# A change to a kernel

A Trainium2 kernel in Tile. Each change is traced through the code before it is run; then its result is given, and at the end why.

## The inputs

From the reference program:

~~~python
D_MODEL = 2048
BATCH = 1
SEQ = 256
DEPTH = 1
GDN_HEADS = 8
GDN_DK = D_MODEL // 16
GDN_DV = D_MODEL // GDN_HEADS
GDN_QK = GDN_HEADS * GDN_DK
GDN_V = GDN_HEADS * GDN_DV
CONV_WIDTH = 4
RET_HEADS = 8
RET_DK = D_MODEL // 16
RET_DV = D_MODEL // RET_HEADS
RET_QK = RET_HEADS * RET_DK
RET_V = RET_HEADS * RET_DV
ROPE_BASE = 10000.0
CHUNK = 64
D_FF = ((8 * D_MODEL // 3 + 255) // 256) * 256
EPS = 1e-6
IN_SPLITS = (2 * GDN_QK + GDN_V, GDN_V, GDN_HEADS, GDN_HEADS,
             RET_QK, RET_QK, RET_V, RET_V, D_MODEL, D_MODEL)
N_IN = sum(IN_SPLITS)
kernel_name = "hybrid_gdn_retention_gated_merge"
_drawn_inputs = setup_inputs
def setup_inputs(seed: int = 0) -> dict:
    key = jax.random.key(seed)
    ks = jax.random.split(key, 16)
    f32 = jnp.float32
    x = jax.random.normal(ks[0], (BATCH, SEQ, D_MODEL), f32)
    norm1_w = 1.0 + 0.02 * jax.random.normal(ks[1], (DEPTH, D_MODEL), f32)
    w_in = jax.random.normal(ks[2], (DEPTH, D_MODEL, N_IN), f32) * D_MODEL ** -0.5
    conv_w = jax.random.normal(ks[3], (DEPTH, CONV_WIDTH, 2 * GDN_QK + GDN_V), f32) * CONV_WIDTH ** -0.5
    a_log = jnp.log(jax.random.uniform(ks[4], (DEPTH, GDN_HEADS), f32, 1.0, 16.0))
    dt = jnp.exp(jax.random.uniform(ks[5], (DEPTH, GDN_HEADS), f32, float(np.log(1e-3)), float(np.log(1e-1))))
    dt_bias = dt + jnp.log(-jnp.expm1(-dt))
    gdn_norm_w = 1.0 + 0.02 * jax.random.normal(ks[6], (DEPTH, GDN_DV), f32)
    ret_norm_w = 1.0 + 0.02 * jax.random.normal(ks[7], (DEPTH, RET_V), f32)
    w_out = jax.random.normal(ks[8], (DEPTH, D_MODEL, D_MODEL), f32) * D_MODEL ** -0.5
    norm2_w = 1.0 + 0.02 * jax.random.normal(ks[9], (DEPTH, D_MODEL), f32)
    w_gate = jax.random.normal(ks[10], (DEPTH, D_MODEL, D_FF), f32) * D_MODEL ** -0.5
    w_up = jax.random.normal(ks[11], (DEPTH, D_MODEL, D_FF), f32) * D_MODEL ** -0.5
    w_down = jax.random.normal(ks[12], (DEPTH, D_FF, D_MODEL), f32) * D_FF ** -0.5
    norm_f_w = 1.0 + 0.02 * jax.random.normal(ks[13], (D_MODEL,), f32)
    return {"x": x, "norm1_w": norm1_w, "w_in": w_in, "conv_w": conv_w, "a_log": a_log,
            "dt_bias": dt_bias, "gdn_norm_w": gdn_norm_w, "ret_norm_w": ret_norm_w,
            "w_out": w_out, "norm2_w": norm2_w, "w_gate": w_gate, "w_up": w_up,
            "w_down": w_down, "norm_f_w": norm_f_w}
def setup_inputs(seed=0):
    import zlib
    import numpy as np
    out = dict(_drawn_inputs(seed))
    spreads = {}
    factors = {'norm1_w': 3.097,
     'gdn_norm_w': 26.863,
     'ret_norm_w': 26.787,
     'norm2_w': 12.971,
     'norm_f_w': 7.703}
    for name, (base, spread) in spreads.items():
        noise = np.random.default_rng([zlib.crc32(name.encode()), seed]).standard_normal(out[name].shape)
        drawn = base * np.exp(spread * noise) if base else spread * noise
        out[name] = __import__('jax').numpy.asarray(drawn.astype(out[name].dtype))
    for name, factor in factors.items():
        out[name] = (out[name] * factor).astype(out[name].dtype)
    return out
~~~

## The kernel

This version passes the check below. Parts that the changes do not touch are left out, as marked.

~~~python
from contextlib import ExitStack
import concourse.bass as bass
import concourse.tile as tile
from concourse import mybir
from concourse._compat import with_exitstack
F32 = mybir.dt.float32
F32R = mybir.dt.float32r
AF = mybir.ActivationFunctionType
ALU = mybir.AluOpType
P = 128
D = 2048
KT = D // P
S = 256
NC = S // P
EPS = 1e-6
DK = 128
NBLK = 4
PAIR = 0
NWARM = 10
HOLD, SUMS_AT = 2, 14
EARLY = 28
Q2 = 2
W_AT0, W_AT, W_TR0, W_TR = 6, 1, 5, 1
PAUSE_M, PAUSE_P = 2, 2
SP_BEFORE, SP_AFTER = 2, 1
SBLK = [(), (2, 3), (2, 3), (3,)]
SPOS = [(), ((7, 7), (16, 8)), ((6, 9), (15, 9)), ((10, 14),)]
SIDE = [(b, i) for b in range(NBLK) for i in SBLK[b]]
MAIN = [(b, i) for b in range(NBLK) for i in range(5) if i not in SBLK[b]]
MAN0 = 30
DLY, STEP = 1, 2
PARTS = [(0, 3), (3, 6), (6, 9), (9, 11)]
PLAIN = [0, 2, 5, 8, 10]
NGRP = 11
STD = [4 * g + i for g in PLAIN for i in range(4)]
SGRP = [4 * g for g in range(NGRP) if g not in PLAIN]
ROW = [([("group", 0), ("group", 2)], [1]), ([("down", 0), ("group", 5)], [3, 4]), ([("down", 1), ("group", 8)], [6, 7]),
       ([("down", 2, (0, 1, 2)), ("group", 10), ("down", 2, (3,))], [9]), ([("down", 3)], [])]
WBUFS = dict(raw=3, hi=2, lo=2)
T1B, T2B = 6, 2
AHEAD, AHEAD2, FETCH = 1, 2, 1
C_ID, C_U, C_L = 0, 128, 256
C_IC = 384
C_MK = C_IC + 32
C_COS = C_MK + 5 * 32
C_SIN = C_COS + S
C_END = C_SIN + S
# ... lines 48 to 52 left out
):
    nc = tc.nc
    V, A_, PE, G = nc.vector, nc.scalar, nc.tensor, nc.gpsimd
    PSUM = bass.MemoryType.PSUM
    con = ctx.enter_context(tc.tile_pool(name="con", bufs=1))
    wts = ctx.enter_context(tc.tile_pool(name="wts", bufs=2))
    act = ctx.enter_context(tc.tile_pool(name="act", bufs=1))
    pp = ctx.enter_context(tc.tile_pool(name="pp", bufs=2, space=PSUM))
    mx = ctx.enter_context(tc.tile_pool(name="mx", bufs=2, space=PSUM))
    sp = ctx.enter_context(tc.tile_pool(name="sp", bufs=4, space=PSUM))
    turns_of = {"unit": 0, "mix": 0}
    sp_free = []
    def ps_sums(name):
        return sp.tile([P, 512], F32, tag="sp", name=name)
    def ps_turn(who, pools, name):
        turns_of[who] += 1
        tag, pool = pools[turns_of[who] % len(pools)]
        return pool.tile([P, 512], F32, tag=tag, name=name)
    def sums_away():
        return unit[0] >= len(sp_free) or sp_free[unit[0]]
    def ps_mix(name):
        if first[0] and unit[0] < EARLY:
            return ps_turn("mix", [("mx", mx), ("pp", pp)], name)
        return ps_turn("mix", [("mx", mx), ("sp", sp)] if sums_away() else [("mx", mx)], name)
    def ps_unit(name):
        if not first[0]:
            return ps_turn("unit", [("pp", pp), ("mx", mx)], name)
        if unit[0] < EARLY:
            return ps_turn("unit", [("sp", sp)], name)
        return ps_turn("unit", [("pp", pp), ("sp", sp)] if sums_away() else [("pp", pp)], name)
    def find_free():
        pair = [u[1] == PAIR for u in units]
        sp_free[:] = [not any(pair[max(0, i - SP_AFTER):i + SP_BEFORE]) for i in range(len(units))]
        busy = [i for i, p in enumerate(pair) if p]
        for i in busy:
            if i + 1 < len(units) and any(pair[i + 1:i + 8]):
                for k in range(i, i + 8):
                    sp_free[min(k, len(units) - 1)] = False
# ... lines 91 to 97 left out
    def wtile(tag, name, dt=F32R):
        bufs = WBUFS[tag]
        if tag in more:
            pool, n = more[tag]
            n[0] += 1
            if n[0] % (bufs + 1) == 0:
                return pool.tile([P, 2048], dt, tag=tag, name=f"{tag}_{name}")
        return wts.tile([P, 2048], dt, tag=tag, name=f"{tag}_{name}", bufs=bufs)
# ... lines 106 to 108 left out
        src, n, name, _ = units[i]
# ... lines 110 to 124 left out
    def split_part(i, r):
        _, n, name, _ = units[i]
        if len(parts) == i:
            parts.append((wtile("hi", name), wtile("lo", name)))
        hi, lo = parts[i]
        w = fetched[i][:, 256:2048] if n == PAIR else fetched[i]
        ia = A_.activation(hi[:, r], w[:, r], AF.Copy)
        iv = V.tensor_tensor(out=lo[:, r], in0=w[:, r], in1=hi[:, r].bitcast(F32), op=ALU.subtract)
        split_ins[i] = ia.ins, iv.ins
    def load_next(pieces=1):
        i = len(loaded)
        if len(fetched) == i:
            fetch_next(pieces)
        if len(parts) == i:
            split_part(i, slice(0, 1792 if units[i][1] == PAIR else units[i][1]))
        loaded.append(parts[i])
    def fetch_pair(src, raw):
        rv = raw.rearrange("p (s n) -> p s n", s=8)
        nc.sync.dma_start(raw[:, 0:1024], src)
        V.tensor_tensor(out=rv[:, 4:6], in0=rv[:, 0:1].to_broadcast([P, 2, 256]), in1=rv[:, 1:3], op=ALU.subtract)
        V.tensor_tensor(out=rv[:, 6], in0=rv[:, 2], in1=rv[:, 4], op=ALU.subtract)
        V.tensor_tensor(out=rv[:, 7], in0=rv[:, 3], in1=rv[:, 6], op=ALU.subtract)
    def after(n, fn):
        events.setdefault(done[0] + n, []).append(fn)
    def chain(gen):
        def step():
            try:
                next(gen)
            except StopIteration:
                return
            after(1, step)
        step()
    def run_units(upto=None):
        while unit[0] < (len(units) if upto is None else upto):
            i = unit[0]
            ahead = i + 1 + (AHEAD if first[0] else AHEAD2)
            while len(fetched) < min(len(units), ahead + FETCH):
                fetch_next()
            while len(loaded) < min(len(units), ahead):
                load_next()
            hi, lo = loaded[i]
            loaded[i] = fetched[i] = parts[i] = None
            unit[0] += 1
            done[0] += 1 if units[i][1] != PAIR or not first[0] else 0
            units[i][3](hi, lo)
            for fn in events.pop(done[0], []):
                fn()
    def flush():
        while events:
            done[0] += 1
            for fn in events.pop(done[0], []):
                fn()
    def feature_major(src, nk, a, name, evac, joined=False):
        o = []
        def begin():
            o.append(ps_unit(f"ps_{name}")[:, :2 * S if joined else S])
        def products(hi, lo, k0, k1):
            for k in range(k0, k1):
                w = hi[:, k * P:(k + 1) * P]
                if joined:
                    PE.matmul(o[0], w, flat(a(k)), start=(k == 0), stop=(k == nk - 1), skip_group_check=True)
                    continue
                PE.matmul(o[0], w, a(k)[:, 0], start=(k == 0), stop=False)
                PE.matmul(o[0], w, a(k)[:, 1], start=False, stop=False)
            for k in range(k0, k1):
                PE.matmul(o[0][:, :S], lo[:, k * P:(k + 1) * P], a(k)[:, 0], start=False, stop=(k == nk - 1),
                          skip_group_check=joined)
        def compute(hi, lo):
            begin()
            g = nk if unit[0] != 3 or not first[0] else nk // Q2
            for k in range(0, nk, g):
                products(hi, lo, k, k + g)
            evac(o[0])
        compute.steps = begin, products, lambda: evac(o[0])
        units.append((src, nk * P, name, compute))
    def start_pair(before):
        c = [units[i][3].steps for i in range(2)]
        for i in range(2):
            fetched.append(wtile("raw", units[i][2], F32))
            parts.append((wtile("hi", units[i][2]), wtile("lo", units[i][2])))
            loaded.append(parts[i])
        for q in range(4):
            before(q)
            r = slice(512 * q, 512 * q + 512)
            for i in range(2):
                nc.sync.dma_start(fetched[i][:, r], units[i][0][:, r])
                split_part(i, r)
        def both(*_):
            for begin, _, _ in c:
                begin()
            for q in range(4):
                for i in range(2):
                    c[i][1](*w[i], 4 * q, 4 * q + 4)
            for _, _, end in c:
                end()
        w = parts[:2]
        units[0] = units[0][:3] + (lambda hi, lo: None,)
        units[1] = units[1][:3] + (both,)
    def flat(t):
        return t.rearrange("p a b -> p (a b)")
    def token_major(src, uh, ul, name, evac, bank):
        pst = []
        def part(kg):
            def compute(hi, lo):
                if kg == 0:
                    pst.extend(bank(f"ps_{name}_{c}") for c in range(NC))
                for c in range(NC):
                    for j in range(4):
                        k = kg * 4 + j
                        w = hi[:, j * 512:(j + 1) * 512]
                        PE.matmul(pst[c], uh[:, k, c * P:(c + 1) * P], w, start=(k == 0), stop=False)
                        PE.matmul(pst[c], ul[:, k, c * P:(c + 1) * P], w, start=False, stop=False)
                for c in range(NC):
                    for j in range(4):
                        k = kg * 4 + j
                        PE.matmul(pst[c], uh[:, k, c * P:(c + 1) * P], lo[:, j * 512:(j + 1) * 512],
                                  start=False, stop=(k == KT - 1))
                if kg == 3:
                    evac(pst)
            return compute
        for kg in range(4):
            units.append((src[kg], 2048, f"{name}_{kg}", part(kg)))
    def token_major_tiles(src, operand, groups, name, evac, bank, by_chunk=False):
        pst = []
        def part(i, g):
            def compute(hi, lo):
                uh, ul = operand(g)
                last = i == len(groups) - 1
                if i == 0:
                    pst.extend(bank(f"ps_{name}_{c}") for c in range(NC))
                def products(c, w, x, start, stop):
                    w = w.rearrange("p (f k n) -> p k f n", f=4, k=4)
                    for k in range(4):
                        for q, u in enumerate(x):
                            PE.matmul(pst[c], u[:, k, c * P:(c + 1) * P], w[:, k],
                                      start=(start and k == 0 and q == 0), stop=(stop and k == 3))
                for c in range(NC):
                    products(c, hi, (uh, ul), i == 0, False)
                    if by_chunk and last:
                        products(c, lo, (uh,), False, True)
                        evac(c, pst[c])
                if by_chunk and last:
                    return
                for c in range(NC):
                    products(c, lo, (uh,), False, last)
                if last:
                    for c in range(NC):
                        evac(c, pst[c])
            return compute
        for i, g in enumerate(groups):
            units.append((src(g).rearrange("f p n -> p f n"), 2048, f"{name}_{i}", part(i, g)))
    def strassen(src, x, zt, name, then, before=None):
        ah, al, sh, sl = x
        T = []
        def lhs(h):
            def a(j, k, c):
                return (ah if h else al)[:, 2 * j + k, c * P:(c + 1) * P]
            def m(j, i):
                return (sh if h else sl)[:, j, i]
            return (
                (lambda j: a(j, 0, 0), 0, 2, 0),
                (lambda j: a(j, 1, 0), 2, 0, 0),
                (lambda j: a(j, 1, 1), 6, 1, 0),
                (lambda j: m(j, 0), 3, 3, 0),
                (lambda j: m(j, 1), 5, 0, 1),
                (lambda j: m(j, 2), 4, 2, 1),
                (lambda j: m(j, 3), 1, 1, 1),
            )
        def part(j):
            def compute(hi, lo):
                if j == 0:
                    T.extend(ps_sums(f"pst_{name}_{i}") for i in range(4))
                for w, h in ((hi, True), (hi, False), (lo, True)):
                    for op, slot, bank, half in lhs(h):
                        PE.matmul(T[bank][:, half * S:(half + 1) * S], op(j), w[:, slot * 256:(slot + 1) * 256],
                                  start=(j == 0 and w is hi and h and half == 0),
                                  stop=(j == KT // 2 - 1 and w is lo), skip_group_check=True)
                if j == KT // 2 - 1:
                    if before:
                        before()
                    finish()
            return compute
        def two(t):
            return t.rearrange("p (a b) -> p a b", a=2)
        def finish():
            Z, s1 = zt(name)
            A_.activation(s1, T[2][:, 0:S], AF.Copy)
            V.tensor_tensor(out=Z[:, 0:2], in0=two(T[0]), in1=s1.unsqueeze(1).to_broadcast([P, 2, S]), op=ALU.add)
            V.tensor_tensor(out=Z[:, 2], in0=T[2][:, S:], in1=Z[:, 1], op=ALU.add)
            V.tensor_tensor(out=Z[:, 3:5], in0=T[3][:, 0:S].unsqueeze(1).to_broadcast([P, 2, S]), in1=Z[:, 1:3],
                            op=ALU.add)
            V.tensor_tensor(out=Z[:, 2:4], in0=two(T[1]), in1=Z[:, 2:4], op=ALU.add)
            then((Z[:, 0:4:3], Z[:, 2:5:2]))
        return [(src[j], PAIR, f"{name}_{j}", part(j)) for j in range(KT // 2)]
    def token_sums(hw, sm, shq, slq):
        A = hw.rearrange("p (a b) t -> p a b t", a=2)
        a11, a21, a12, a22 = A[:, :, 0, 0:P], A[:, :, 0, P:S], A[:, :, 1, 0:P], A[:, :, 1, P:S]
        V.tensor_tensor(out=sm[:, :, 0], in0=a21, in1=a22, op=ALU.add)
        V.tensor_tensor(out=sm[:, :, 2], in0=a21, in1=a11, op=ALU.subtract)
        V.tensor_tensor(out=sm[:, :, 1], in0=sm[:, :, 0], in1=a11, op=ALU.subtract)
        V.tensor_tensor(out=sm[:, :, 3], in0=a12, in1=sm[:, :, 1], op=ALU.subtract)
        def fl4(t):
            return t.rearrange("p a b t -> p (a b t)")
        A_.activation(fl4(shq), fl4(sm), AF.Copy)
        V.tensor_tensor(out=fl4(slq), in0=fl4(sm), in1=fl4(shq).bitcast(F32), op=ALU.subtract)
    def spread(main, other, lead=1, tail=0):
        out, k = [], 0
        span = max(len(main) - lead - tail, 1)
        for i, u in enumerate(main):
            out.append(u)
            upto = min(len(other), max(0, (i + 1 - lead) * len(other) // span)) if i + 1 > lead else 0
            while k < upto:
                out.append(other[k])
                k += 1
        return out + other[k:]
    w1s = con.tile([P, KT], F32, name="w1s")
    cs = con.tile([P, C_END], F32, name="cs")
    ident = cs[:, C_ID:C_ID + P]
    uincl = cs[:, C_U:C_U + P]
    lstr = cs[:, C_L:C_L + P]
    ones = con.tile([P, P], F32, name="ones")
    V.memset(ones, 1.0)
    wz = wts.tile([P, 2048], F32R, tag="lo", name="wz", bufs=WBUFS["lo"])
    V.memset(wz[:, 0:512].bitcast(F32), 0.0)
    A_.activation(wz[:, 512:1024], wz[:, 0:512].bitcast(F32), AF.Copy)
    pz = ps_mix("pz")
    for i in range(NWARM):
        PE.matmul(pz, wz[:, 512:640], wz[:, 512:1024], start=True, stop=True)
    mhalf = con.tile([P, 16], F32, name="mhalf")
    V.memset(mhalf, -0.5)
    cosr = cs[:, C_COS:C_COS + S]
    sinr = cs[:, C_SIN:C_SIN + S]
    def rms_scale(ss, r, name):
        t = con.tile([P, NC], F32, tag="rms_t", name=f"rms_{name}")
        V.tensor_scalar(out=t, in0=ss, scalar1=1.0 / D, scalar2=EPS, op0=ALU.mult, op1=ALU.add)
        G.tensor_tensor(out=r, in0=t, in1=mhalf[:, :NC], op=ALU.pow)
        pb = ps_mix(f"rb_{name}")
        dg = con.tile([P, NC, P], F32, tag="rms_d", name=f"dg_{name}")
        for c in range(NC):
            V.tensor_scalar(out=dg[:, c], in0=ident, scalar1=r[:, c:c + 1], scalar2=None, op0=ALU.mult)
            PE.matmul(pb[:, c * P:(c + 1) * P], ones, dg[:, c], start=True, stop=True)
        return pb
    u2 = act.tile([P, KT, 2, S], F32R, tag="a0", name="u2")
    uh, ul = u2[:, :, 0], u2[:, :, 1]
    xs = act.tile([P, KT, S], F32, tag="a2", name="xs")
    xq = act.tile([P, KT, S], F32, tag="a3", name="xq")
    mm = {}
    mix = tc.tile_pool(name="mix", bufs=1)
    mixp = mix.__enter__()
    def t1(name, n=S):
        return mixp.tile([P, 260], F32, tag="t1", name=name, bufs=T1B)[:, :n]
    def t2(name):
        return mixp.tile([P, 512], F32, tag="t2", name=name, bufs=T2B)
    def mt(shape, tag, name, dt=F32):
        return mixp.tile(shape, dt, tag=tag, name=name)
    rstd_t = mixp.tile([P, NC], F32, name="rstd_t")
    rstd_b = mixp.tile([P, S], F32, name="rstd_b")
    Ei = mixp.tile([P, NBLK, 4, P], F32, name="Ei")
    usl = mixp.tile([P, KT // 2, 4, P], F32R, name="usl")
    beta = mixp.tile([P, NC, 8], F32, name="beta")
    eg = mixp.tile([P, NC, 8], F32, name="eg")
    neg = mixp.tile([P, NC, 8], F32, name="neg")
    el = mixp.tile([P, NC, 8], F32, name="el")
    cvw = mixp.tile([P, 32, 4], F32, name="cvw")
    gws = mixp.tile([P, S], F32, name="gws")
    def halves(t):
        return t.rearrange("p (a b) -> p a b", a=2)
    def z_tiles(name):
        return mt([P, 5, S], "Z", f"Z_{name}"), t1(f"s1_{name}")
    def v4(ps, n=P):
        return ps[:, :4 * n].rearrange("p (a b) -> p a b", a=4)
    def cb4(off, n):
        return cs[:, off:off + n].unsqueeze(1).to_broadcast([P, 4, n])
    def conv_unit(b, i, name, dst, then):
        def evac(o):
            if done[0] <= HOLD + 1:
                after(HOLD + 1 - done[0], lambda: finish(o))
            else:
                finish(o)
        def finish(o):
            cl = t1(f"cl_{name}")
            A_.activation(cl, o[:, S:], AF.Copy)
            after(1, lambda: taps(o, cl))
# ... lines 408 to 422 left out
    def new_parts(i):
        mm[i] = act.tile([P, KT // 2, 2, S], F32R, tag=f"a{2 + i}", name=f"m{i}")
    def merged_parts(b, j):
        k = 4 * (b % 2) + 2 * j
        return mm[b // 2][:, k:k + 2, 0], mm[b // 2][:, k:k + 2, 1]
    def split_rest():
        new_parts(1)
        if "wait" in mm:
            for j in range(2):
                hv, lv = merged_parts(2, j)
                w = halves(mm["wait"][:, 512 * j:512 * j + 512])
                A_.activation(hv, w, AF.Copy)
                V.tensor_tensor(out=lv, in0=w, in1=hv.bitcast(F32), op=ALU.subtract)
    def sums_of_u():
        mm["ush"] = act.tile([P, KT // 2, 4, P], F32R, tag="a3", name="ush")
        for q in range(4):
            sa, sv = split_ins[unit[0]]
            with tc.issue_after(sa), tc.issue_after(sv):
                hw = mt([P, 5, S], "Z", f"hw_{q}")[:, 0:4]
                for j in range(4):
                    A_.activation(hw[:, j], xs[:, 4 * q + j], AF.Copy, scale=w1s[:, 4 * q + j:4 * q + j + 1])
                sm = mt([P, NC, 512], "oa", f"sm_{q}").rearrange("p a (b t) -> p a b t", b=4)
                r = slice(2 * q, 2 * q + 2)
                token_sums(hw, sm, mm["ush"][:, r], usl[:, r])
            yield
    class LateSums:
        def __getitem__(self, r):
            return mm["ush"][r]
    def block(b):
        hs = slice(2 * b, 2 * b + 2)
        T = {}
# ... lines 454 to 467 left out
        def prefetch():
            queue = nc.sync if b == 0 else nc.scalar
            T["sc"] = mt([P, 2, 3 * P], "sc", f"sc_{b}")
            queue.dma_start(T["sc"], dmat[b])
            T["rws"] = mt([P, 512], "rws", f"rws_{b}")
            queue.dma_start(T["rws"], rnw[:, b * 512:(b + 1) * 512])
        def head_dst(kind, h):
            def dst():
                if h == 0:
                    T[kind] = mt([P, 2, S], kind + "T", f"{kind}T_{b}")
                return T[kind][:, h]
            return dst
        def head_then(nxt=None, wait=1):
            def then(d):
                if nxt:
                    after(wait, nxt)
            return then
        def triangle():
# ... lines 486 to 533 left out
            MT = T["MT"] = mt([P, 4, P], "MT", f"MT_{b}")
# ... lines 535 to 537 left out
            Q = mt([P, 4, 32], "Pc", f"Q_{b}")
# ... lines 539 to 550 left out
            R = mt([P, 4, 32], "R", f"R_{b}")
            RT = mt([P, 4, 32], "RT", f"RT_{b}")
# ... lines 553 to 577 left out
            def two(name, lhs, rhs):
                ps = ps_mix(f"{name}_{b}")
                for h in range(2):
                    PE.matmul(ps[:, h * S:(h + 1) * S], lhs(h), rhs(h), start=True, stop=True)
                return ps
# ... lines 583 to 616 left out
            V.tensor_scalar(out=rqs, in0=T["rq"], scalar1=DK ** -0.5, scalar2=None, op0=ALU.mult)
# ... lines 618 to 645 left out
        def v_then(h, d):
            def then(vt):
                T[f"vt{h}{d}"] = vt
                if d == 1:
                    after(2 if b == 0 and h == 0 else 1, lambda: v_tokens(h))
            return then
# ... lines 652 to 665 left out
        def rot_evac(i):
            def evac(ps):
                o = t1(f"ro_{b}_{i}")
                A_.activation(o, ps[:, S:], AF.Copy)
                after(1, lambda: turn(ps, o))
            def turn(ps, o):
                V.tensor_tensor(out=o, in0=ps[:, :S], in1=o, op=ALU.add)
                if i == 0:
                    T["rot"] = mt([P, 4, S], "rv", f"rot_{b}")
                ra = t1(f"ra_{b}_{i}")
                rb_ = t1(f"rb_{b}_{i}")
                V.tensor_tensor(out=ra, in0=o, in1=cosr, op=ALU.mult)
                V.tensor_tensor(out=rb_[0:64], in0=o[64:128], in1=sinr[64:128], op=ALU.mult)
                V.tensor_tensor(out=rb_[64:128], in0=o[0:64], in1=sinr[0:64], op=ALU.mult)
                V.tensor_tensor(out=T["rot"][:, i], in0=ra, in1=rb_, op=ALU.add)
                if i == 3:
                    after(1, scores)
            return evac
        def scores():
            rot = T["rot"]
            sc = T["sc"]
            for h in range(2):
                ps = ps_mix(f"psc_{b}_{h}")
                PE.matmul(ps[:, 0:S], rot[:, h, 0:P], rot[:, 2 + h], start=True, stop=True)
                PE.matmul(ps[:, S:S + P], rot[:, h, P:S], rot[:, 2 + h, P:S], start=True, stop=True)
                V.tensor_tensor(out=sc[:, h], in0=ps[:, 0:3 * P], in1=sc[:, h], op=ALU.mult)
        def rv_evac(pst):
            vr = T["vr"] = mt([P, NC, 512], "rv", f"vr_{b}")
            for c in range(NC):
                A_.activation(halves(vr[:, c]), pst[c], AF.Copy, scale=rstd_t[:, c:c + 1])
            after(1, retention)
# ... lines 697 to 727 left out
        def gate_evac(i, which, silu):
            def evac(pst):
                if which + "_done" not in T:
                    after(1, lambda: evac(pst))
                    return
                left[0] -= 1
                if left[0] == 0 and b == NBLK - 1:
                    with tc.high_priority(offset=100):
                        run(pst)
                else:
                    run(pst)
            def run(pst):
                o = T[which]
                for c in range(NC):
# ... lines 742 to 749 left out
                        mm["last"] = V.tensor_tensor(out=halves(T["oa"][:, c]), in0=halves(T["oa"][:, c]),
                                                     in1=halves(T["ob"][:, c]), op=ALU.add).ins
# ... lines 752 to 759 left out
        def merge(j):
# ... lines 761 to 769 left out
            if b // 2 not in mm:
                if j == 0:
                    mm["wait"] = flat(mt([P, 5, S], "Z", "wait"))
                A_.activation(mm["wait"][:, 512 * j:512 * j + 512], ps, AF.Copy)
                return
            hv, lv = merged_parts(b, j)
# ... lines 776 to 791 left out
        for i, evac in enumerate(evacs):
# ... lines 793 to 817 left out
    def x_part(q):
        r = slice(4 * q, 4 * q + 4)
        nc.sync.dma_start(xs[:, r], xT[:, r])
        for k in range(4 * q, 4 * q + 4):
            A_.activation(uh[:, k], xs[:, k], AF.Copy, scale=w1s[:, k:k + 1])
            V.scalar_tensor_tensor(out=ul[:, k], in0=xs[:, k], scalar=w1s[:, k:k + 1],
                                   in1=uh[:, k].bitcast(F32), op0=ALU.mult, op1=ALU.subtract)
# ... lines 825 to 836 left out
    def squares():
        with tc.issue_after(split_ins[HOLD][0]):
            for q in range(4):
                r = slice(4 * q, 4 * q + 4)
                A_.activation(flat(xq[:, r]), flat(xs[:, r]), AF.Square)
        with tc.issue_after(split_ins[HOLD][1]):
            n = KT // 2
            while n >= 1:
                V.tensor_tensor(out=xq[:, 0:n], in0=xq[:, 0:n], in1=xq[:, n:2 * n], op=ALU.add)
                n //= 2
    def input_norm():
        sx = xq[:, 0]
        pss = ps_mix("ss_n1")
        for c in range(NC):
            PE.matmul(pss[:, c:c + 1], sx[:, c * P:(c + 1) * P], ones[:, 0:1], start=True, stop=True)
        rb = rms_scale(pss[:, :NC], rstd_t, "n1")
        V.tensor_copy(rstd_b, rb[:, :S])
        V.tensor_tensor(out=cosr, in0=cosr, in1=rstd_b, op=ALU.mult)
        V.tensor_tensor(out=sinr, in0=sinr, in1=rstd_b, op=ALU.mult)
    def decay():
        V.tensor_tensor(out=wabs, in0=wabs, in1=w1s.unsqueeze(2).to_broadcast([P, KT, 32]), op=ALU.mult)
# ... lines 858 to 863 left out
        yield
        pab = ps_mix("pab")
        for c in range(NC):
            PE.matmul(pab[:, c * 16:(c + 1) * 16], abT[:, c * P:(c + 1) * P], cs[:, C_IC:C_IC + 16],
                      start=True, stop=True)
        ab = mt([P, NC, 16], "ab", "ab")
        for c in range(NC):
            V.tensor_scalar(out=ab[:, c], in0=pab[:, c * 16:(c + 1) * 16], scalar1=rstd_t[:, c:c + 1],
                            scalar2=None, op0=ALU.mult)
        av = mt([P, NC, 8], "av", "av")
        V.tensor_tensor(out=av, in0=ab[:, :, 8:16], in1=dt8.unsqueeze(1).to_broadcast([P, NC, 8]), op=ALU.add)
        A_.activation(beta, ab[:, :, 0:8], AF.Sigmoid)
        ea = mt([P, 8], "ea", "ea")
# ... lines 877 to 879 left out
        tex = mt([P, NC, 8], "tex", "tex")
        A_.activation(tex, tabs, AF.Exp, scale=-1.0)
        tln = mt([P, NC, 8], "tln", "tln")
        A_.activation(tln, tex, AF.Ln, bias=1.0)
        sp = mt([P, NC, 8], "sp", "sp")
        gt = mt([P, NC, 8], "gt", "gt")
        V.scalar_tensor_tensor(out=sp, in0=av, scalar=0.0, in1=tln, op0=ALU.max, op1=ALU.add)
        V.scalar_tensor_tensor(out=gt, in0=sp, scalar=-1.0, in1=ea.unsqueeze(1).to_broadcast([P, NC, 8]),
                               op0=ALU.mult, op1=ALU.mult)
        gflat = gt.rearrange("p c h -> p (c h)")
        yield
        pe_ = ps_mix("pe")
        PE.matmul(pe_[:, 0:16], uincl, gflat, start=True, stop=True)
        PE.matmul(pe_[:, 16:32], lstr, gflat, start=True, stop=True)
        A_.activation(eg.rearrange("p c h -> p (c h)"), pe_[:, 0:16], AF.Exp)
        A_.activation(el.rearrange("p c h -> p (c h)"), pe_[:, 16:32], AF.Exp)
        V.tensor_scalar(out=neg, in0=eg, scalar1=-1.0, scalar2=None, op0=ALU.mult)
        for b in range(NBLK):
            pd = ps_mix(f"pd_{b}")
            lg = v4(t2(f"lg_{b}"))
            for p in range(4):
                c, h = p // 2, 2 * b + p % 2
                V.tensor_scalar(out=lg[:, p], in0=lstr, scalar1=gt[:, c, h:h + 1], scalar2=None, op0=ALU.mult)
                PE.matmul(pd[:, p * P:(p + 1) * P], lg[:, p], uincl, start=True, stop=True)
            A_.activation(flat(Ei[:, b]), pd, AF.Exp)
            V.tensor_tensor(out=Ei[:, b], in0=Ei[:, b], in1=uincl.unsqueeze(1).to_broadcast([P, 4, P]), op=ALU.mult)
    events.setdefault(SUMS_AT, []).append(lambda: chain(sums_of_u()))
    events.setdefault(HOLD + 1, []).insert(0, squares)
    events.setdefault(HOLD + 1, []).insert(1, lambda: (input_norm(), after(1, lambda: chain(decay()))))
    run_units()
    flush()
    mix.__exit__(None, None, None)
    units.clear()
    loaded.clear()
    fetched.clear()
    parts.clear()
    events.clear()
    done[0] = unit[0] = 0
    first[0] = False
    with tc.tile_pool(name="ffn", bufs=1) as ffn:
        for tag in WBUFS:
            more[tag] = ffn, [0]
        hT = ffn.tile([P, 24, S], F32, tag="f", name="hT")
        for q in range(2):
            nc.scalar.dma_start(hT[:, 8 * q:8 * q + 8], xT[:, 8 * q:8 * q + 8])
        w2s = ffn.tile([P, KT], F32, name="w2s")
        nc.scalar.dma_start(w2s, w2)
        wfs = ffn.tile([P, KT], F32, name="wfs")
        nc.scalar.dma_start(wfs, wf)
        h2 = act.tile([P, KT, 2, S], F32R, tag="a0", name="h2")
        hh, hl = h2[:, :, 0], h2[:, :, 1]
        sh = act.tile([P, KT // 2, 4, P], F32R, tag="a2", name="sh")
        sl = act.tile([P, KT // 2, 4, P], F32R, tag="a3", name="sl")
        y = ffn.tile([P, NC, D], F32, name="y")
        rt2 = ffn.tile([P, NC], F32, name="rt2")
        sq = [ffn.tile([P, NC, 4], F32, name=f"sq{i}") for i in range(2)]
        def two(t):
            return t.rearrange("p (a b) -> p a b", a=2)
        def square(i, c, q, src):
            junk = ffn.tile([P, 512], F32, tag="jk", name=f"jk{i}_{c}_{q}")
            A_.activation(junk, src, AF.Square, accum_out=sq[i][:, c, q:q + 1])
        def rstd(i, r, cs_):
            n = f"{i}_{cs_.start}"
            w = cs_.stop - cs_.start
            t = ffn.tile([P, NC], F32, tag="rq", name=f"rq{n}", bufs=2)[:, :w]
            V.tensor_reduce(out=t, in_=sq[i][:, cs_], axis=mybir.AxisListType.X, op=ALU.add)
            V.tensor_scalar(out=t, in0=t, scalar1=1.0 / D, scalar2=EPS, op0=ALU.mult, op1=ALU.add)
            G.tensor_tensor(out=r[:, cs_], in0=t, in1=mhalf[:, :w], op=ALU.pow)
        def wo_evac(f):
            def evac(o):
                for i in range(2):
                    V.tensor_tensor(out=hT[:, f], in0=o[:, i * S:(i + 1) * S], in1=hT[:, f], op=ALU.add)
                A_.activation(hh[:, f], hT[:, f], AF.Copy, scale=w2s[:, f:f + 1])
                V.scalar_tensor_tensor(out=hl[:, f], in0=hT[:, f], scalar=w2s[:, f:f + 1], in1=hh[:, f].bitcast(F32),
                                       op0=ALU.mult, op1=ALU.subtract)
                if f % 4 == 3:
                    after(1, lambda: turn_h(f // 4))
                    after(2 if f == KT - 1 else 1, lambda: sums_of_h(f // 4))
            return evac
        def turn_h(q):
            for c in range(NC):
                ps = ps_mix(f"py_{q}_{c}")
                for j in range(4):
                    PE.transpose(out=ps[:, j * P:(j + 1) * P], in_=hT[:, 4 * q + j, c * P:(c + 1) * P], identity=ident)
                A_.activation(y[:, c, 512 * q:512 * q + 512], ps, AF.Copy)
                square(0, c, q, ps)
            if q == 3:
                after(1, lambda: rstd(0, rt2, slice(0, NC)))
        def sums_of_h(q):
            hw = ffn.tile([P, 5, S], F32, tag="Z", name=f"hw{q}")[:, 0:4]
            for j in range(4):
                A_.activation(hw[:, j], hT[:, 4 * q + j], AF.Copy, scale=w2s[:, 4 * q + j:4 * q + j + 1])
            sm = ffn.tile([P, 2, 4, P], F32, tag="sg", name=f"sm{q}", bufs=2)
            r = slice(2 * q, 2 * q + 2)
            token_sums(hw, sm, sh[:, r], sl[:, r])
        def z_tiles(name):
            return ffn.tile([P, 5, S], F32, tag="Z", name=f"Z_{name}"), \
                ffn.tile([P, S], F32, tag="s1", name=f"s1_{name}")
        fhl = {}
        downs, turns, turned = [0], [], []
        part_of = {g: pi for pi, (g0, g1) in enumerate(PARTS) for g in range(g0, g1)}
        last = len(PARTS) - 1
        def get_f(pi):
            if pi not in fhl:
                if pi == last:
                    t = act.tile([P, 16, S], F32R, tag="a3", name=f"f{pi}")
                else:
                    t = ffn.tile([P, 24, S], F32R, tag="f", name=f"f{pi}")
                n = 4 * (PARTS[pi][1] - PARTS[pi][0])
                fhl[pi] = t[:, :n], t[:, n:2 * n]
            return fhl[pi]
        def may_turn(g):
            pi = part_of[g]
            return sides_left[0] == 0 if pi == last else downs[0] >= pi
        def run_turns():
            for g, fn in list(turns):
                if may_turn(g):
                    turns.remove((g, fn))
                    after(1, fn)
        def group(g):
            H = {}
            def gate(c, z):
                if c == 0:
                    H["sg"] = ffn.tile([P, 4, S], F32, tag="sg", name=f"sg_g{g}", bufs=2)
                v = H["sg"][:, 2 * c:2 * c + 2]
                A_.activation(v, z, AF.Silu, scale=rt2[:, c:c + 1])
            def up(c, z):
                v = H["sg"][:, 2 * c:2 * c + 2]
                V.scalar_tensor_tensor(out=v, in0=z, scalar=rt2[:, c:c + 1], in1=v, op0=ALU.mult, op1=ALU.mult)
                if c == NC - 1:
                    if may_turn(g):
                        after(1, turn)
                    else:
                        turns.append((g, turn))
            def turn():
                fh, fl = get_f(part_of[g])
                sg = H["sg"].rearrange("p a b -> p (a b)")
                for m in range(2):
                    ps = ps_unit(f"ptr_g{g}_{m}")
                    for i in range(2):
                        f = (2 * m + i) * P
                        for c in range(NC):
                            PE.transpose(out=ps[:, i * S + c * P:i * S + (c + 1) * P],
                                         in_=sg[:, 2 * c * S + f:2 * c * S + f + P], identity=ident)
                    j = 4 * (g - PARTS[part_of[g]][0]) + 2 * m
                    A_.activation(flat(fh[:, j:j + 2]), ps, AF.Copy)
                    V.tensor_tensor(out=flat(fl[:, j:j + 2]), in0=ps, in1=flat(fh[:, j:j + 2]).bitcast(F32),
                                    op=ALU.subtract)
                turned.append(g)
            return gate, up
        def plain_group(g):
            i = 4 * PLAIN.index(g)
            for w, n, fn in zip((wgate, wup), "gu", group(g)):
                token_major_tiles(lambda q, w=w: w[i:i + 4, :, 512 * q:512 * q + 512],
                                  lambda q: (hh[:, 4 * q:4 * q + 4], hl[:, 4 * q:4 * q + 4]), range(4), f"w{n}{g}",
                                  lambda c, ps, fn=fn: after(1 + c, lambda: fn(c, two(ps))), ps_unit)
        sides_left = [0]
        def strassen_group(g):
            def then(fn, up):
                def run(Z):
                    for c in range(NC):
                        after(c * STEP, lambda c=c: fn(c, Z[c]))
                    if up:
                        sides_left[0] -= 1
                        run_turns()
                return run
            sides_left[0] += 1
            i, (gate, up) = SGRP.index(4 * g), group(g)
            return (strassen(wst[i, 0], (hh, hl, sh, sl), z_tiles, f"sg{g}", then(gate, False)) +
                    strassen(wst[i, 1], (hh, hl, sh, sl), z_tiles, f"su{g}", then(up, True)))
        def down(pi, blocks=range(4)):
            g0, g1 = PARTS[pi]
            def operand(g):
                assert g in turned, (g, turned)
                return tuple(t[:, 4 * (g - g0):4 * (g - g0) + 4] for t in fhl[pi])
            def evac(q):
                def add(c, ps):
                    v = y[:, c, 512 * q:512 * q + 512]
                    V.tensor_tensor(out=v, in0=ps, in1=v, op=ALU.add)
                    if pi == last:
                        square(1, c, q, v)
                def fn(c, ps):
                    if pi == last and q == 3:
                        add(c, ps)
                        rstd(1, rtf, slice(c, c + 1))
                        if c == 0:
                            V.tensor_scalar(out=y[:, c], in0=y[:, c], scalar1=rtf[:, c:c + 1], scalar2=None, op0=ALU.mult)
                        else:
                            V.tensor_scalar(out=dgf, in0=ident, scalar1=rtf[:, c:c + 1], scalar2=None, op0=ALU.mult)
                        return
                    after(1 if pi == last else 1 + c, lambda: add(c, ps))
                    if q == 3 and c == NC - 1:
                        downs[0] += 1
                        run_turns()
                return fn
            for q in blocks:
                token_major_tiles(lambda g, q=q: wdown[4 * q:4 * q + 4, :, 512 * g:512 * g + 512], operand,
                                  range(g0, g1), f"wd{pi}_{q}", evac(q), ps_unit, by_chunk=(pi == last and q == 3))
        def listed(make):
            n = len(units)
            make()
            got = units[n:]
            del units[n:]
            return got
        rtf = ffn.tile([P, NC], F32, name="rtf")
        dgf = ffn.tile([P, P], F32, name="dgf")
        for f in range(KT):
            feature_major(wout[f], KT, lambda k: mm[k // 8][:, k % 8], f"wo{f}", wo_evac(f), joined=True)
        for mains, sides in ROW:
            main = listed(lambda: [(plain_group if kind == "group" else down)(*n) for kind, *n in mains])
            units.extend(spread(main, sum((strassen_group(g) for g in sides), []), 0, 3))
        find_free()
        load_next()
        with tc.issue_after(mm["last"]):
            load_next()
        run_units(MAN0)
        with tc.manual_schedule(engines={nc.vector.engine}):
            run_units()
            flush()
            oT = act.tile([P, KT, S], F32, tag="a2", name="oT")
            for c in range(NC):
                for q in range(4):
                    ps = ps_sums(f"po_{c}_{q}")
                    for j in range(4):
                        f = 4 * q + j
                        r, v = slice(j * P, (j + 1) * P), y[:, c, f * P:(f + 1) * P]
                        if c == 0:
                            PE.transpose(out=ps[:, r], in_=v, identity=ident)
                        else:
                            PE.matmul(ps[:, r], v, dgf, start=True, stop=True)
                    t = slice(c * P, (c + 1) * P)
                    if c == 0 and q % 2:
                        for f in range(4 * q, 4 * q + 4):
                            A_.activation(oT[:, f, t], ps[:, (f % 4) * P:(f % 4 + 1) * P], AF.Copy, scale=wfs[:, f:f + 1])
                    else:
                        V.tensor_tensor(out=oT[:, 4 * q:4 * q + 4, t], in0=v4(ps),
                                        in1=wfs[:, 4 * q:4 * q + 4].unsqueeze(2).to_broadcast([P, 4, P]), op=ALU.mult)
                    nc.sync.dma_start(out[:, 4 * q:4 * q + 4, t], oT[:, 4 * q:4 * q + 4, t])
def _constants():
    import numpy as np
    i = np.arange(P)
    cst = np.zeros((P, C_END), np.float32)
    cst[:, C_ID:C_ID + P] = np.eye(P)
    cst[:, C_U:C_U + P] = i[:, None] <= i[None, :]
    cst[:, C_L:C_L + P] = i[:, None] > i[None, :]
    r, j = (i % 32)[:, None], np.arange(32)[None, :]
    cst[:, C_IC:C_IC + 32] = r == j
    def level(r, j, s):
        return (r // (2 * s) == j // (2 * s)) & ((r // s) % 2 == 1) & ((j // s) % 2 == 0)
    cst[:, C_MK:C_MK + 32] = level(j, r, 1)
    for lv in range(1, 5):
        cst[:, C_MK + 32 * lv:C_MK + 32 * lv + 32] = level(r, j, 1 << lv)
    inv = (np.float32(10000.0) ** (-np.arange(0, DK, 2, dtype=np.float32) / np.float32(DK))).astype(np.float32)
    ang = (np.arange(S, dtype=np.float32)[None, :] * inv[:, None]).astype(np.float32).astype(np.float64)
    cst[:64, C_COS:C_COS + S] = np.cos(ang)
    cst[64:, C_COS:C_COS + S] = np.cos(ang)
    cst[:64, C_SIN:C_SIN + S] = np.sin(ang)
    cst[64:, C_SIN:C_SIN + S] = -np.sin(ang)
    lg = np.log1p(-np.exp2(-5.0 - np.arange(8)))
    t = np.arange(S)
    dist = t[None, :] - t[:, None]
    dm = np.where(dist >= 0, np.exp(np.maximum(dist, 0)[None] * lg[:, None, None]), 0.0) * DK ** -0.5
    dm = np.concatenate([dm[:, :P, :], dm[:, P:, P:]], axis=2)
    dm = dm.reshape(NBLK, 2, P, 3 * P).transpose(0, 2, 1, 3)
    return cst, np.ascontiguousarray(dm.astype(np.float32))
def kernel(**inputs):
# ... lines 1146 to 1151 left out
    def cols(w, idx):
        k, n = w.shape[0] // P, w.shape[1] // P
        t = w.reshape(k, P, n, P).transpose(2, 1, 0, 3).reshape(n, P, k * P)
        return t if idx is None else t[idx]
    def pairs(ws):
        t = np.stack(ws, axis=1).reshape(KT // 2, 2, P, len(ws), 2, 256)
        t = np.stack([t[:, i, :, :, j] for i, j in ((0, 1), (0, 0), (1, 1), (1, 0))], axis=3)
        return t.transpose(2, 0, 1, 3, 4).reshape(len(ws), KT // 2, P, 1024)
    def groups(w):
        return pairs([w[:, g * P:g * P + 512] for g in SGRP])
    def vec(w):
        return np.ascontiguousarray(w.reshape(-1, P).T)
    def rep(w):
        return np.broadcast_to(w.reshape(1, -1), (P, w.size))
    gdn = [[8 + 2 * b, 9 + 2 * b, 2 * b, 2 * b + 1] + [16 + 4 * b + j for j in range(4)] for b in range(NBLK)]
    ret = [[8 + 2 * b, 9 + 2 * b, 2 * b, 2 * b + 1] for b in range(NBLK)]
    tg = cols(w_in[:, :4096], None)
    tr = cols(w_in[:, 6160:8208], None)
    wqk = np.concatenate([np.concatenate([tg[gdn[b]], tr[ret[b]]]) for b in range(NBLK)])
    def tm(b, i):
        o = (8208, 10256, 14352, 4096, 12304)[i] + 512 * b
        return w_in[:, o:o + 512]
# ... lines 1174 to 1179 left out
    ops = dict(
        xT=x.T.reshape(KT, P, S).transpose(1, 0, 2), wab=wab, wqk=wqk, wtm=wtm, wsm=wsm,
        wout=cols(a["w_out"][0], None), wgate=cols(a["w_gate"][0], STD), wup=cols(a["w_up"][0], STD),
        wst=np.stack([groups(a["w_gate"][0]), groups(a["w_up"][0])], axis=1),
        wdown=cols(a["w_down"][0], None), w1=vec(a["norm1_w"]), w2=vec(a["norm2_w"]), wf=vec(a["norm_f_w"]),
        convw=conv, alog=rep(a["a_log"]), dtb=rep(a["dt_bias"]), gnw=rep(a["gdn_norm_w"]),
        rnw=rep(a["ret_norm_w"]), cst=cst, dmat=dmat,
    )
    nc = bacc.Bacc("TRN2", target_bir_lowering=False, num_devices=1)
    arrays, args = {}, []
    for name, v in ops.items():
        v = np.ascontiguousarray(v)
        arrays[f"in_{name}_dram"] = v
        args.append(nc.dram_tensor(f"in_{name}_dram", v.shape, mybir.dt.from_np(v.dtype), kind="ExternalInput").ap())
    args.append(nc.dram_tensor("out_0_dram", (P, KT, S), F32, kind="ExternalOutput").ap())
# ... lines 1195 to 1197 left out
    o = np.asarray(r.results[0]["out_0_dram"])
    return np.ascontiguousarray(o.transpose(2, 1, 0).reshape(1, S, D)).astype(f32, copy=False)
~~~

## The check

Each version is built for the chip and then run in the instruction-level simulator with its race detector on. The run must end, and the outputs must be finite and agree with the reference within bounds. A version can fail by a data race, a semaphore race, a deadlock, NaN or inf, wrong values, a read of memory that it has not written, or a refusal by the build. The simulator fills memory that was never written with NaN and refuses most reads of bytes that still belong to an earlier tile. Tile gives a tile its slot at its first write; tiles of one tag take their slots in the order in which the code first writes them, while other ready work may be reordered; a deadlock over slots is found when the kernel is built.

## Change 1, to the kernel above

~~~diff
--- before.py
+++ after.py
@@ -945,6 +945,35 @@
             V.tensor_reduce(out=t, in_=sq[i][:, cs_], axis=mybir.AxisListType.X, op=ALU.add)
             V.tensor_scalar(out=t, in0=t, scalar1=1.0 / D, scalar2=EPS, op0=ALU.mult, op1=ALU.add)
             G.tensor_tensor(out=r[:, cs_], in0=t, in1=mhalf[:, :w], op=ALU.pow)
+        def sums_so_far():
+            V.tensor_reduce(out=rtp, in_=sq[1][:, :, 0:3], axis=mybir.AxisListType.X, op=ALU.add)
+            V.tensor_scalar(out=rtp, in0=rtp, scalar1=1.0 / D, scalar2=EPS, op0=ALU.mult, op1=ALU.add)
+        def rstd_last(c):
+            t = ffn.tile([P, NC], F32, tag="rq", name=f"rql{c}", bufs=2)[:, :1]
+            V.tensor_scalar(out=t, in0=sq[1][:, c, 3:4], scalar1=1.0 / D, scalar2=rtp[:, c:c + 1], op0=ALU.mult,
+                            op1=ALU.add)
+            G.tensor_tensor(out=rtf[:, c:c + 1], in0=t, in1=mhalf[:, :1], op=ALU.pow)
+            V.tensor_scalar(out=dgf[:, c], in0=ident, scalar1=rtf[:, c:c + 1], scalar2=None, op0=ALU.mult)
+        def turn_y(q, c):
+            if not oT:
+                oT.append(act.tile([P, KT, S], F32, tag="a2", name="oT"))
+            ps = ps_sums(f"po_{c}_{q}")
+            for j in range(4):
+                f = 4 * q + j
+                PE.transpose(out=ps[:, j * P:(j + 1) * P], in_=y[:, c, f * P:(f + 1) * P], identity=ident)
+            for j in range(4):
+                f = 4 * q + j
+                A_.activation(oT[0][:, f, c * P:(c + 1) * P], ps[:, j * P:(j + 1) * P], AF.Copy, scale=wfs[:, f:f + 1])
+        def scale_y(c):
+            pb = ps_mix(f"rbf_{c}")
+            PE.matmul(pb[:, 0:P], ones, dgf[:, c], start=True, stop=True)
+            t = slice(c * P, (c + 1) * P)
+            for q in range(4):
+                o = oT[0][:, 4 * q:4 * q + 4, t]
+                V.tensor_tensor(out=o, in0=o, in1=pb[:, 0:P].unsqueeze(1).to_broadcast([P, 4, P]), op=ALU.mult)
+                (nc.sync, nc.scalar)[q % 2].dma_start(out[:, 4 * q:4 * q + 4, t], o)
+        oT = []
+        rtp = ffn.tile([P, NC], F32, name="rtp")
         def wo_evac(f):
             def evac(o):
                 for i in range(2):
@@ -1061,13 +1090,17 @@
                 def fn(c, ps):
                     if pi == last and q == 3:
                         add(c, ps)
-                        rstd(1, rtf, slice(c, c + 1))
+                        rstd_last(c)
                         if c == 0:
-                            V.tensor_scalar(out=y[:, c], in0=y[:, c], scalar1=rtf[:, c:c + 1], scalar2=None, op0=ALU.mult)
-                        else:
-                            V.tensor_scalar(out=dgf, in0=ident, scalar1=rtf[:, c:c + 1], scalar2=None, op0=ALU.mult)
+                            after(1, lambda: turn_y(3, 0))
+                            after(1, lambda: scale_y(0))
                         return
                     after(1 if pi == last else 1 + c, lambda: add(c, ps))
+                    if pi == last and c == NC - 1:
+                        for i in range(NC):
+                            after(2, lambda i=i: turn_y(q, i))
+                        if q == 2:
+                            after(2, sums_so_far)
                     if q == 3 and c == NC - 1:
                         downs[0] += 1
                         run_turns()
@@ -1082,7 +1115,7 @@
             del units[n:]
             return got
         rtf = ffn.tile([P, NC], F32, name="rtf")
-        dgf = ffn.tile([P, P], F32, name="dgf")
+        dgf = ffn.tile([P, NC, P], F32, name="dgf")
         for f in range(KT):
             feature_major(wout[f], KT, lambda k: mm[k // 8][:, k % 8], f"wo{f}", wo_evac(f), joined=True)
         for mains, sides in ROW:
@@ -1096,25 +1129,8 @@
         with tc.manual_schedule(engines={nc.vector.engine}):
             run_units()
             flush()
-            oT = act.tile([P, KT, S], F32, tag="a2", name="oT")
-            for c in range(NC):
-                for q in range(4):
-                    ps = ps_sums(f"po_{c}_{q}")
-                    for j in range(4):
-                        f = 4 * q + j
-                        r, v = slice(j * P, (j + 1) * P), y[:, c, f * P:(f + 1) * P]
-                        if c == 0:
-                            PE.transpose(out=ps[:, r], in_=v, identity=ident)
-                        else:
-                            PE.matmul(ps[:, r], v, dgf, start=True, stop=True)
-                    t = slice(c * P, (c + 1) * P)
-                    if c == 0 and q % 2:
-                        for f in range(4 * q, 4 * q + 4):
-                            A_.activation(oT[:, f, t], ps[:, (f % 4) * P:(f % 4 + 1) * P], AF.Copy, scale=wfs[:, f:f + 1])
-                    else:
-                        V.tensor_tensor(out=oT[:, 4 * q:4 * q + 4, t], in0=v4(ps),
-                                        in1=wfs[:, 4 * q:4 * q + 4].unsqueeze(2).to_broadcast([P, 4, P]), op=ALU.mult)
-                    nc.sync.dma_start(out[:, 4 * q:4 * q + 4, t], oT[:, 4 * q:4 * q + 4, t])
+            turn_y(3, 1)
+            scale_y(1)
 def _constants():
     import numpy as np
     i = np.arange(P)
~~~

### Trace

**Step 1, the diff by hunk.**
- Hunk 1 adds `sums_so_far` (writes `rtp` from `sq[1][:, :, 0:3]`) and `rstd_last(c)` (reads `sq[1][:, c, 3:4]` and `rtp[:, c:c+1]`, writes `rtf` and `dgf[:, c]`). It adds `turn_y(q, c)`: tag `sp` banks, with `oT` under tag `a2`. It adds `scale_y(c)`: a `ps_mix` bank, `oT` and the output DMAs on sync and scalar. It also adds the list `oT` and the tile `rtp` [P, 2].
- Hunk 2: for the last part at q = 3, `rstd` becomes `rstd_last(c)`. For c = 0, `turn_y(3, 0)` and `scale_y(0)` are queued by `after(1)`. For the other q, at c = 1, `turn_y(q, i)` is queued by `after(2)`, and for q = 2 `sums_so_far` as well.
- Hunk 3: `dgf` grows from [P, 128] to [P, 2, 128].
- Hunk 4: the tail loop becomes `turn_y(3, 1)` and `scale_y(1)`.

**Step 2, the units of the last part.** `PARTS[3] = (9, 11)`, so each block q of `down(3)` has `groups` = 9, 10, two units. Four blocks give eight units, named U0 to U7. The last `ROW` entry is `([("down", 3)], [])`. With `other` empty, `spread` appends nothing between the main units, so U0 to U7 are consecutive and are the final units. Block q occupies U(2q) and U(2q+1).

**Step 3, the event clock.** `run_units` performs `done[0] += 1 if units[i][1] != PAIR or not first[0] else 0`. Here `first[0]` is False, so every unit adds one. Let U0 run at done = d; Uk then runs at d + k. The order within one unit is increment, `units[i][3](hi, lo)`, then `events.pop(done[0], [])`. An event filed for d + k therefore is issued after the compute body of Uk.

**Step 4, first trip, q = 0.** U1 ends the block, and `evac(c, pst[c])` calls `fn` inside the compute at done = d + 1. Each c files its `add` at d + 2, and c = 1 files `turn_y(0, 0)` and `turn_y(0, 1)` at d + 3. Are the columns of `y` complete when transposed? The adds are issued after U2 and the turns after U3, so Tile records the read after the write. Both have the final residual sum, since part 3 is the last part. This closes with `after(1 if pi == last else 1 + c, lambda: add(c, ps))`.

**Step 5, middle trip, q = 1.** U3 ends the block at d + 3, the adds go to d + 4 and the turns to d + 5. `q` is the parameter of `evac(q)` and `i` is bound as a default, so neither closure is rebound late.

**Step 6, trip q = 2.** U5 ends the block at d + 5. Its adds are filed at d + 6, where `square(1, c, 2, v)` fills `sq[1][:, c, 2]`. Then `after(2, sums_so_far)` files the reduction at d + 7. Its three input columns are complete by then.

**Step 7, last trip, q = 3.** Is `rtp` written before `rstd_last` reads it? U7 runs at done = d + 7. This block has `by_chunk=True`, and U7 is `last`, so within the compute body the code runs `products(c, lo, (uh,), False, True)` and then `evac(c, pst[c])`. For c = 0 that calls `fn(0, ...)` directly. `pi == last and q == 3` holds, so `add(0, ps)` and `rstd_last(0)` run immediately, with no `after`. `rstd_last(0)` issues `V.tensor_scalar(... scalar2=rtp[:, c:c + 1] ...)`. Then c = 1 does the same for `rtp[:, 1:2]`. Only when the compute returns does `events.pop(d + 7)` call `sums_so_far`.

**Step 8, any other writer of `rtp`.** The printed code has only the allocation `rtp = ffn.tile([P, NC], F32, name="rtp")` and the two instructions of `sums_so_far`. No memset and no earlier call exist. Both reads thus precede the first write in program order. Tile's dependencies follow that order, so the later write is treated as a write after a read, not as the producer. The vector engine is also under `manual_schedule`, which gives no reason for the reduction to move ahead. The 8 bytes per partition of `rtp` were never written at the read, and the tile does not even have its slot from a first write.

**Step 9, could the clock be off by one?** If q = 2 ended at U4, the event would fall at d + 6. It does not: `last = i == len(groups) - 1` with two groups holds only at the odd units. No side units extend the gap, as step 2 shows. The order stays compute of U7, then the reduction.

**Step 10, downstream value.** With NaN fill, `t`, `rtf`, `dgf[:, c]` and the matmul in `scale_y` would become NaN. That is a consequence of the same read; the unwritten read is met first.

**Step 11, `oT` and tag `a2`.** `turn_y(0, 0)` makes the tile after U3. The tag's previous tile is `sh`, read by the Strassen units, all of which come before the `down(3)` row. Its readers are already traced, so the slot passes on in order. The four `oT` feature ranges of each token half are filled by `turn_y(0..3, c)` before `scale_y(c)`: for c = 0 the two calls queue in that order at d + 8, and for c = 1 they follow `flush`. This closes.

**Step 12, PSUM and operands.** `scale_y` multiplies `ones` by a diagonal, giving rstd of each token on all partitions, in 128 columns of one bank. The vector multiply has one PSUM input (`pb`) and one SBUF input, which respects the Trainium skill's PSUM page (at most one tensor input from PSUM). GpSimd's `pow` has SBUF operands only. A [P, 1] SBUF scalar beside an immediate is an allowed operand form for VectorE. `dgf` adds 512 bytes per partition and `rtp` little; the growth is small. The `sp` banks are rotated with Tile waits, and the transposes have traced evacuations by ScalarE.

**Step 13, finding.** One fault is certain on every schedule: `rstd_last` in U7's compute reads `rtp` before `sums_so_far`, which is filed behind that same unit. The other new accesses close. The forecast is a refusal of a read of never written memory; NaN in the output would only follow from it.

Verdict before the run: it reads memory that it has not written, or goes out of bounds (chance of passing: 3 in 100).

### Result

The version read memory that it had not written, or went out of bounds.

~~~text
RuntimeError: Attempt to read data for sbuf tensor rtp_7635 (id: 930) accessed memory that's potentially conflicting with
  - jk_3_1_0_7351 (line 375, id: 889)
~~~

## Trying a fix

Step 7 found this fault. `rtp_7635` is the `rtp` read by `rstd_last` inside U7, before `sums_so_far` is issued at d + 7; its bytes still belong to `jk_3_1_0_7351`, likely a `mix` tile of block 3. The reduction must be issued after U6's adds and before U7.

~~~diff
--- before.py
+++ after.py
@@ -1101,5 +1101,5 @@
                             after(2, lambda i=i: turn_y(q, i))
                         if q == 2:
-                            after(2, sums_so_far)
+                            after(1, sums_so_far)
                     if q == 3 and c == NC - 1:
                         downs[0] += 1
~~~

At q = 2 both adds are already filed for d + 6 when c = 1 files `sums_so_far`, so it is appended behind them and their squares, and is issued before U7's compute. `rtp` then has its producer, and the mean square keeps one EPS. No tile or slot is added. The remaining risk is a second fault that the early stop hid in `oT`, the `sp` banks or the output DMAs; the printed accesses there appear ordered. Chance of passing: 90 in 100.

The patched version passed the check.

The run confirms that filing the reduction one unit earlier cures the refused read, and that the rest of change 1 then passes the simulator; the patched version was not run on a chip. The patch gives up no part of the change, and adds no order beyond what the read needs. That `jk_3_1_0` is a `mix` tile of block 3 is a guess at left-out lines. The printed code shows no other place to mend.

## Why change 1 failed

The rule that decides the case is that a read takes its value from a write issued before it in program order; a later write is only ordered behind the read. The order comes from `run_units`, which calls `units[i][3](hi, lo)` before `events.pop(done[0], [])`. That most reads of bytes still belonging to an earlier tile are refused comes from the check.

Before the change, `rstd` reduced all of `sq[i][:, cs_]` directly after `add`, inside the same call, so no event stood between.

A chip would be harmed (not run): `rstd_last` would use stale bytes in place of the scaled sum over the first three of the four column blocks, so `rtf` and the output would be wrong.

The trace in hindsight. The forecast was right, and step 7 decided it. Steps 4 to 6, which give d + 5, d + 6 and d + 7 their contents, hold as well.

Step 8's "were never written at the read" holds only for writes to `rtp`, if the earlier tile's bytes had been written. Its remark that the tile has no slot from a first write agrees with the message, in which the bytes conflict with those of `jk_3_1_0`. Step 10's "With NaN fill" and step 13's "a refusal of a read of never written memory" miss the form of the refusal: it was over bytes that still belonged to that earlier tile.

The trace named no second fault. The patched version keeps `scale_y`, the `a2` tile and the larger `dgf`, which supports the closures of steps 11 and 12 as far as the simulator checks.

To carry over. When a partial result is moved into a delayed event and every unit adds one to the count, count the units to its first reader, and check whether that reader sits in a compute body, which then runs before the events of the same count.
